# A change to a kernel

A Trainium2 kernel in raw Bass. Each change is traced through the code before it is run; then its result is given, and at the end why.

## The inputs

From the reference program:

~~~python
D_MODEL = 1024
BATCH = 1
SEQ = 2048
DEPTH = 2
DEC_BATCH = 1
DEC_SEQ = 64
PAST_LEN = 2048
CHUNK = 64
HEAD_DIM = 64
QBLK = 128
BRANCH_W = D_MODEL // 2
H_A = BRANCH_W // HEAD_DIM
A_BACK_CHUNKS = 8
A_WINDOW = A_BACK_CHUNKS * CHUNK
A_REL_CLIP = 128
H_B = BRANCH_W // HEAD_DIM
FORGET_BIAS_INIT = 4.0
H_C = BRANCH_W // HEAD_DIM
KV_C = max(1, H_C // 4)
C_WINDOW = 128
C_BACK_CHUNKS = C_WINDOW // CHUNK
H_D = BRANCH_W // HEAD_DIM
H_IDX = 4
D_IDX = 64
TOPK_MAX = 256
NUM_BUCKETS = 32
T5_MAX_DISTANCE = 128
NORM_EPS = 1e-6
NEG_INF = -1e30
N_AB = DEPTH - DEPTH // 2
N_CD = DEPTH // 2
D_A = H_A * HEAD_DIM
D_B = H_B * HEAD_DIM
D_C = H_C * HEAD_DIM
D_D = H_D * HEAD_DIM
D_MIX = D_A + D_B
AB_SIZES = (D_A, D_A, D_A, D_A, D_B, D_B, D_B, D_B, H_B)
CD_SIZES = (D_C, KV_C * HEAD_DIM, KV_C * HEAD_DIM, D_C, D_D, HEAD_DIM, HEAD_DIM, H_IDX * D_IDX, D_IDX, H_IDX, D_D)
P_AB = sum(AB_SIZES)
P_CD = sum(CD_SIZES)
kernel_name = 'hybrid_chunk_stream_encoder_step'
~~~

The reference program's inputs, by name, type and shape:

~~~text
x_prompt: float32 [1, 2048, 1024]
x_sample: float32 [1, 64, 1024]
cache_a_k: float32 [1, 1, 512, 8, 64]
cache_a_v: float32 [1, 1, 512, 8, 64]
cache_b_k: float32 [1, 1, 2048, 8, 64]
cache_b_v: float32 [1, 1, 2048, 8, 64]
cache_b_logf: float32 [1, 1, 2048, 8]
cache_c_k: float32 [1, 1, 128, 2, 64]
cache_c_v: float32 [1, 1, 128, 2, 64]
cache_d_k: float32 [1, 1, 2048, 64]
cache_d_v: float32 [1, 1, 2048, 64]
cache_d_idx: float32 [1, 1, 2048, 64]
norm_g: float32 [2, 1024]
w_in_ab: float32 [1, 1024, 4104]
b_forget: float32 [1, 8]
a_rel_table: float32 [1, 257, 8]
w_out_ab: float32 [1, 1024, 1024]
w_in_cd: float32 [1, 1024, 2756]
sinks_c: float32 [1, 8]
w_out_cd: float32 [1, 1024, 1024]
t5_table: float32 [32, 16]
final_g: float32 [1024]
~~~

## The kernel

This version passes the check below. Parts that the changes do not touch are left out, as marked.

~~~python
import numpy as np
import concourse.bass as bass
from concourse import mybir
from contextlib import ExitStack
F32 = mybir.dt.float32
BF16 = mybir.dt.bfloat16
F32R = mybir.dt.float32r
I32 = mybir.dt.int32
ALU = mybir.AluOpType
ACT = mybir.ActivationFunctionType
AX = mybir.AxisListType
P = 128
D = 1024
KT = D // P
SEQ = 2048
NB = SEQ // P + 1
LAST = NB - 1
ROWS = NB * P
HD = 64
PAIR = 2 * HD
HALF = D // 2
BANK = 512
CHUNK_TILES = BANK // P
TOPK = 256
NIDX = 4
RC = -(-ROWS // BANK)
TUNITS = HALF // P * RC
# ... lines 28 to 33 left out
FIRST_SEL = 2
# ... lines 35 to 51 left out
def allocate(nc, stack, prefix):
# ... lines 53 to 57 left out
    def sb(name, shape, dt=F32):
        return stack.enter_context(nc.sbuf_tensor(f"{prefix}_{name}", shape, dt))
    def ps(name, shape=(P, BANK), dt=F32):
        return stack.enter_context(nc.psum_tensor(f"{prefix}_{name}", list(shape), dt))
    def sem(name):
        sems.append(nc.alloc_semaphore(f"{prefix}_{name}"))
        return sems[-1]
# ... lines 65 to 80 left out
        self.bank = [ps(f"bank{k}") for k in range(4)]
# ... lines 82 to 125 left out
        for lo, hi, bucket in self.d.t5_runs:
# ... lines 127 to 133 left out
        dst, src = self.tile[k][:, h, c0:c1], self.bank[n % 4][:, 0:c1 - c0]
# ... lines 135 to 142 left out
def first_norm(nc, d, h_hi, h_lo):
    with ExitStack() as st:
        sb, ps, sem = allocate(nc, st, "norm1")
        NX = 3
# ... lines 147 to 167 left out
            def _(sp):
                tiles.load(sp)
                sp.dma_start(g[:], d.g1).then_inc(consts, 16)
                sp.dma_start(ident[:], d.ident).then_inc(consts, 16)
                tiles.move(sp)
            @block.scalar
            def _(act):
                def load(b):
                    if b >= NX:
                        act.wait_ge(turned, (b - NX + 1) * G)
                    act.dma_start(x[b % NX][:], d.x[b * P:(b + 1) * P, :]).then_inc(xin[b % NX], 16)
                for b in range(NX):
                    load(b)
                def square(b):
                    act.wait_ge(xin[b % NX], 16 * (b // NX + 1))
                    if b >= 1:
                        act.wait_ge(squared, b)
                    nc.scalar.activation(sq[:], x[b % NX][:], ACT.Square,
                                         accum_out=ss[:, b:b + 1]).then_inc(squared, 1)
                square(0)
                for b in range(NB):
                    if b + 1 < NB:
                        square(b + 1)
                    act.wait_ge(kept, (b + 1) * G)
                    nc.scalar.activation(h_hi[:, :, b * P:(b + 1) * P], h[b % 2][:], ACT.Copy).then_inc(rounded, 1)
                    if b + NX < NB:
                        load(b + NX)
            @block.gpsimd
            def _(pool):
                nc.gpsimd.memset(expo[:], -0.5).then_inc(fixed, 1)
                pool.wait_ge(fixed, 1)
                for b in range(NB):
                    pool.wait_ge(varied, b + 1)
                    nc.gpsimd.tensor_tensor(rstd[:, b:b + 1], var[:, b:b + 1], expo[:], ALU.pow).then_inc(rooted, 1)
                    pool.wait_ge(rooted, b + 1)
                    nc.gpsimd.tensor_tensor(x[b % NX][:], x[b % NX][:], rstd[:, b:b + 1].broadcast_to([P, D]), ALU.mult
                                            ).then_inc(scaled, 1)
            @block.tensor
            def _(pe):
                pe.wait_ge(consts, 32)
                for b in range(NB):
                    pe.wait_ge(scaled, b + 1)
                    for q in range(G):
                        u = b * G + q
                        if u >= 4:
                            pe.wait_ge(kept, u - 3)
                        for k in range(CHUNK_TILES):
                            f = (q * CHUNK_TILES + k) * P
                            last = nc.tensor.transpose(pT[u % 4][:, k * P:(k + 1) * P], x[b % NX][:, f:f + P], ident[:])
                        last.then_inc(turned, 1)
                    for n in pieces_behind(b):
                        tiles.reverse(pe, n)
# ... lines 220 to 255 left out
def project(nc, sems, hT, W, pA, stage, passes, groups, w_view, dests):
    w_in, w_free, mm, ev, stored, passed_sp = sems
    units = [(j, n, c, r) for j, (kind, _) in enumerate(groups) for n, (c, r) in enumerate(group_units(kind))]
    NU = len(units)
# ... lines 260 to 313 left out
def project_semaphores(sem, banks=2):
# ... lines 315 to 317 left out
def project_ab(nc, d, h_hi, h_lo):
    GW = BANK // 2
    PASSES, GROUPS = 2, 4 * HALF // GW
    with ExitStack() as st:
        sb, ps, sem = allocate(nc, st, "ab")
# ... lines 323 to 335 left out
        small, fmm, fz, chain, exped, lned, gated, fsum, fst, wf_split = (sem(n) for n in (
            "small", "f_products", "f_logits", "f_chain", "f_exp", "f_ln", "f_gates", "f_sums", "f_stored", "wf_split"))
# ... lines 338 to 343 left out
        chunks = [(c, min(BANK, ROWS - c)) for c in range(0, ROWS, BANK)]
# ... lines 345 to 348 left out
        NU = len(units)
# ... lines 350 to 426 left out
            def _(pool):
                pool.wait_ge(fst, 48)
                pool.wait_ge(fsum, 2)
                for x, line in enumerate((az, seq_s)):
                    if x:
                        pool.wait_ge(nf_out, 32)
                    nc.gpsimd.tensor_copy(z[:].bitcast(F32R), line[:]).then_inc(nf_split, 1)
                    pool.wait_ge(nf_split, 2 * x + 1)
                    nc.gpsimd.tensor_tensor(line[:], line[:], z[:], ALU.subtract).then_inc(nf_split, 1)
                    pool.wait_ge(nf_split, 2 * x + 2)
                    pool.dma_start(d.nf[x, 0], z[:]).then_inc(nf_out, 16)
                    pool.dma_start(d.nf[x, 1], line[:]).then_inc(nf_out, 16)
                pool.wait_ge(nf_out, 64)
# ... lines 440 to 469 left out
            def _(act):
                act.wait_ge(small, 48)
                nc.scalar.activation(wf_hi[:], wf[:], ACT.Copy).then_inc(wf_split, 1)
                round_group(act, 0, 0)
                act.wait_ge(chain, 1)
                nc.scalar.activation(az[:], az[:], ACT.Exp, scale=-1.0).then_inc(exped, 1)
                act.wait_ge(exped, 1)
                nc.scalar.activation(az[:], az[:], ACT.Ln, bias=1.0).then_inc(lned, 1)
                evacuate(act, (0,), True, lambda eng, i, j: None if isinstance(i, int) else round_group(eng, i, j))
# ... lines 479 to 500 left out
HEADS = 8
GROUP = BANK // P
BAND = 4
BIAS_ORDER = (0, 1, 2, 3, 4, 0, 1, 2, 4, 0, 2, 3, 4, 0, 1, 3, 4)
class KeyPlan:
    def __init__(self, kind, n_cache):
# ... lines 507 to 509 left out
        self.chunks, self.chunks_of = [], []
# ... lines 511 to 541 left out
        NT = len(self.chunks)
# ... lines 543 to 546 left out
        AHEAD = 5
        due = [mine[0] - AHEAD for mine in self.chunks_of]
        self.early = [u for u in range(len(self.units)) if due[u] <= 0]
        self.max_at = [[] for _ in range(NT)]
        self.rows_at = [[] for _ in range(NT)]
# ... lines 552 to 565 left out
        order = [("bias", 0, x) for x in range(2)] if kind == "A" else []
# ... lines 567 to 575 left out
        self.order = order
# ... lines 577 to 580 left out
        for t, i0, n, at in pieces:
# ... lines 582 to 592 left out
def attention_by_keys(nc, d, kind, q_src, k_src, v_src, ck_src, cv_src, n_cache, out_dst):
    plan = KeyPlan(kind, n_cache)
    NT, NU = len(plan.chunks), len(plan.units)
    SHIFT = HD
    FORGET = HD + 2
    AUX = HD + 4 if kind == "B" else FORGET
    VW = HD + 1
    with ExitStack() as st:
        sb, ps, sem = allocate(nc, st, "att" + kind)
        pair = range(2)
        ident = sb("ident", [P, P])
        if kind == "B":
            identb, tri, tri_t = (sb(n, [P, P], BF16) for n in ("identb", "tri", "tri_t"))
# ... lines 606 to 613 left out
        q_b = [sb(f"q_b{j}", [AUX, ROWS], F32R) for j in pair]
# ... lines 615 to 621 left out
        ident_r = sb("ident_r", [P, P], F32R)
        NPT = 4
        pt = [sb(f"pt{k}", [P, BANK]) for k in range(NPT)]
        mx = [sb(f"mx{k}", [P, GROUP, 8]) for k in pair]
        nm = [sb(f"nm{k}", [P, GROUP, 1]) for k in pair]
        shift = [sb(f"shift{k}", [P, GROUP, FORGET], F32R) for k in pair]
# ... lines 628 to 630 left out
        p_s = [ps(f"p_s{k}") for k in pair]
        p_t = [ps(f"p_t{k}") for k in range(3)]
        p_o = [ps(f"p_o{k}") for k in pair]
        p_x = ps("p_x")
# ... lines 635 to 641 left out
        row_turned, row_kept, bias_turned, bias_kept, bias_laid, t_biased = (sem(n) for n in (
            "row_turned", "row_kept", "bias_turned", "bias_kept", "bias_laid", "t_biased"))
# ... lines 644 to 721 left out
        with nc.Block() as block:
            @block.sync
            def _(sp):
                sp.dma_start(ident[:], d.ident).then_inc(consts, 16)
                if kind == "B":
                    for dst, src in ((identb, d.identb), (tri, d.tri), (tri_t, d.tri_t)):
                        sp.dma_start(dst[:], src).then_inc(consts, 16)
                for h in range(HEADS):
                    if kind == "A":
                        bias_loads(sp, h)
                    for n in range(ITEMS):
                        item_loads(sp, h, n)
                        if n == 1 and kind == "B":
                            forget_loads(sp, h)
                    if h % 2 == 1 and h >= 3:
                        store(sp, h // 2 - 1)
                store(sp, HEADS // 2 - 1)
                sp.wait_ge(o_stored, 16 * (HEADS // 2))
            @block.gpsimd
            def _(pool):
                pool.wait_ge(fixed, FIXED)
                for h in range(HEADS):
                    value_loads(pool, h)
                    split_keys(pool, h, 0)
                    split_keys(pool, h, 2)
                    if kind == "A":
                        j = h % 2
                        pool.wait_ge(bias_kept, 2 * h + 2)
                        at = BAND + 1
                        while at < len(BIAS_ORDER):
                            n = 1
                            while at + n < len(BIAS_ORDER) and BIAS_ORDER[at + n] == BIAS_ORDER[at] + n:
                                n += 1
                            first = BIAS_ORDER[at]
                            done = nc.gpsimd.tensor_copy(bias_t[j][:, at * P:(at + n) * P], bias_t[j][:, first * P:(first + n) * P])
                            at += n
                        done.then_inc(bias_laid, 1)
# ... lines 759 to 795 left out
                def shift_row(u):
                    blocks, g = plan.units[u][1], plan.use["row", u]
                    pe.wait_ge(shifted, u + 1)
                    bank_free(pe, g)
                    for i in range(len(blocks)):
                        done = nc.tensor.matmul(p_s[g % 2][0:FORGET, i * P:(i + 1) * P], shift[u % 2][:, i, :], ident_r[:],
                                                start=(i == 0), stop=(i + 1 == len(blocks)))
                    done.then_inc(row_turned, 1)
# ... lines 804 to 894 left out
                def keep_row(u):
                    h, blocks = plan.units[u]
                    g = plan.use["row", u]
                    w = len(blocks) * P
                    act.wait_ge(row_turned, u + 1)
                    nc.scalar.activation(q_b[h % 2][SHIFT:FORGET, blocks[0] * P:blocks[0] * P + w],
                                         p_s[g % 2][SHIFT:FORGET, 0:w], ACT.Copy).then_inc(row_kept, 1)
# ... lines 902 to 922 left out
            def _(dve):
# ... lines 924 to 962 left out
                def add_bias(c):
                    h = plan.units[plan.chunks[c][0]][0]
                    if c == plan.first_of_head[h]:
                        dve.wait_ge(bias_laid, h + 1)
                    if c >= NST:
                        dve.wait_ge(exped, c - NST + 1)
                    dve.wait_ge(t_done, c + 1)
                    for at, n, x in plan.bias_runs(c):
                        done = nc.vector.tensor_tensor(s_t[c % NST][:, at * P:(at + n) * P], p_t[c % 3][:, at * P:(at + n) * P],
                                                       bias_t[h % 2][:, x * P:(x + n) * P], ALU.add)
                    done.then_inc(t_biased, 1)
                def output(u):
                    h, blocks = plan.units[u]
                    n, p = len(blocks), h // 2
                    view = p_x[:].rearrange("p (i c) -> p i c", c=P)
# ... lines 978 to 1023 left out
class BlockPlan:
    def __init__(self, kind, n_cache):
# ... lines 1026 to 1029 left out
        self.chunks, self.chunks_of = [], []
        for u, (b, x) in enumerate(self.units):
# ... lines 1032 to 1040 left out
            for i, nth, a, n, is_near in mine:
# ... lines 1042 to 1044 left out
                self.fills[-1][1].append(len(self.parts))
                self.parts.append((u, i, nth, a, n, is_near, CHUNK_TILES - room))
                room -= n
            self.parts_of.append(range(begin, len(self.parts)))
            self.fills_of.append(range(fill, len(self.fills)))
# ... lines 1050 to 1055 stand in the diff
        due = [mine[0] - AHEAD for mine in self.chunks_of]
        self.early = [u for u in range(len(self.units)) if due[u] <= 0]
        self.fills_at = [[] for _ in range(NT)]
        self.rows_at = [[] for _ in range(NT)]
        self.masks_at = [[] for _ in range(NT)]
# ... lines 1061 to 1065 left out
        for u in range(len(self.early), len(self.units)):
            begin = max(due[u - 1], 0)
            steps = due[u] - begin
# ... lines 1069 to 1075 stand in the diff
                for s in range(steps):
                    self.masks_at[begin + s] += turn[len(turn) * s // steps:len(turn) * (s + 1) // steps]
                if b not in self.early_blocks:
                    self.blocks_at[max(due[u - 3], 0)].append(b)
                    self.split_at[max(min(due[u - 3] + 2, begin - 1), 0)].append(b)
                    self.near_at[due[u]].append(b)
        self.turn_at = [[] for _ in range(NT + 2)]
        for u, mine in enumerate(self.chunks_of):
            self.turn_at[mine[-1] + 2].append(u)
        order = [("mask", b, k) for b in self.early_blocks for k in turns(b)]
        for n, u in enumerate(self.early):
            order += [("fill", f) for f in self.fills_of[u]]
            if n:
# ... lines 1089 to 1096 stand in the diff
        self.last_part = [self.fills[f][1][-1] for f in range(len(self.fills))]
def attention_by_blocks(nc, d, kind, q_first, key_srcs, out_dst):
    n_cache = {"C": 1, "D": SEQ // P}[kind]
    plan = BlockPlan(kind, n_cache)
    NT, NU = len(plan.chunks), len(plan.units)
    NK = {"C": 2, "D": 1}[kind]
    SHIFT = HD
    AUX = HD + 2
    VW = HD + 1
    NQ, NPT, NST, NMASK, NES = 3, 4, 3, 3, 8
    with ExitStack() as st:
        sb, ps, sem = allocate(nc, st, "att" + kind)
        pair, kvs = range(2), range(NK)
        ident = sb("ident", [P, P])
        ident_r = sb("ident_r", [P, P], F32R)
# ... lines 1112 to 1120 left out
        q_b = [sb(f"q_b{k}", [AUX, HEADS, P], F32R) for k in range(NQ)]
# ... lines 1122 to 1124 left out
        pt = [sb(f"pt{k}", [P, BANK]) for k in range(NPT)]
        s_t = [sb(f"s_t{k}", [P, BANK]) for k in range(NST)]
        junk = [sb(f"junk{k}", [P, BANK], BF16) for k in pair]
        mx = [sb(f"mx{k}", [P, GROUP, 8]) for k in pair]
        nm = [sb(f"nm{k}", [P, GROUP, 1]) for k in pair]
        shift = [sb(f"shift{k}", [P, GROUP, AUX], F32R) for k in pair]
# ... lines 1131 to 1133 left out
        if kind == "C":
# ... lines 1135 to 1137 left out
            total = [sb(f"total{k}", [P, GROUP, 1]) for k in pair]
        else:
            identb = sb("identb", [P, P], BF16)
            msk = [sb(f"msk{k}", [P, ROWS], BF16) for k in range(NMASK)]
# ... lines 1142 to 1149 stand in the diff
         mask_turned, mask_kept, near_q, near_k, scored, part_done, negated, shifted, row_turned, row_kept, t_done, t_biased,
         exped, valued, o_kept, turned, inverted, o_out, sink_less, sink_out, sinks_set) = (sem(n) for n in (
            "consts", "fixed", "ident_kept", "bias_turned", "bias_kept", "key_rounded", "key_split", "v_in", "q_rounded",
            "q_copied", "q_split", "mask_turned", "mask_kept", "near_q", "near_k", "scored", "part_done", "negated", "shifted",
# ... lines 1154 to 1157 left out
        mask_in = [sem(f"mask_in{k}") for k in range(NMASK)]
# ... lines 1159 to 1162 left out
        chunks_of_block = lambda b: range(plan.chunks_of[2 * b][0], plan.chunks_of[2 * b + 1][-1] + 1)
# ... lines 1164 to 1175 left out
        def query_loads(sp, b):
            if b >= 2:
                sp.wait_ge(q_split, b - 1)
            for half in (slice(0, HD), slice(HD, P)):
                for odd in range(2):
                    src = d.qg2[q_first:q_first + TUNITS].rearrange("(c r) p n -> r p c n", r=RC)[
# ... lines 1182 to 1184 left out
        def mask_loads(sp, b):
# ... lines 1186 to 1190 left out
            src = d.adm2[:, (1 - b) * P:2 * P] if b < FIRST_SEL else d.select[b, :, 0:w]
            sp.dma_start(msk[b % NMASK][:, 0:w], src).then_inc(mask_in[b % NMASK], 16)
# ... lines 1193 to 1195 left out
        def value_loads(pool, g):
            prompt, own, cached = key_srcs(g)[2:]
            pool.dma_start(v[g][:, 0:LAST, 0:HD], prompt).then_inc(v_in, 16)
# ... lines 1199 to 1206 stand in the diff
                    pe.wait_ge(row_kept, last[1] + 1)
                else:
                    pe.wait_ge(mask_kept, plan.masks_before[last[1]] + last[2] + 1)
        with nc.Block() as block:
            @block.sync
            def _(sp):
                sp.dma_start(ident[:], d.ident).then_inc(consts, 16)
                sp.dma_start(bias[:], (d.bias_c if kind == "C" else d.bias_d).rearrange("h p n -> p h n")).then_inc(consts, 16)
# ... lines 1215 to 1237 left out
            def _(pool):
                def prepare(b):
# ... lines 1240 to 1243 left out
                    if kind == "D":
                        w, x = plan.tiles[b] * P, off(b) * P
                        pool.wait_ge(mask_in[b % NMASK], 16 * (b // NMASK + 1))
                        if b >= 2:
                            pool.wait_ge(part_done, plan.parts_of[2 * b - 3][-1] + 1)
                        nc.gpsimd.tensor_tensor(
                            near[b % 2][:, :, x:2 * P], bias[:, :, x:2 * P],
                            msk[b % NMASK][:, w - 2 * P + x:w].unsqueeze(1).broadcast_to([P, HEADS, 2 * P - x]), ALU.add
                            ).then_inc(near_q, 1)
# ... lines 1253 to 1259 stand in the diff
                            near_t[b % 2][:, n], bias_t[:, n],
                            msk_t[b % 2][:, t * P:(t + 1) * P].unsqueeze(1).broadcast_to([P, HEADS, P]), ALU.add)
                    done.then_inc(near_k, 1)
# ... lines 1263 to 1268 left out
                def subtract_sinks(u):
                    pool.wait_ge(negated, 2 * u + 1)
                    if u >= 2:
                        pool.wait_ge(sink_out, u - 1)
                    nc.gpsimd.tensor_tensor(sunk[u % 2][:], nm[u % 2][:], sink[:, u % 2 * GROUP:(u % 2 + 1) * GROUP].unsqueeze(2),
                                            ALU.add).then_inc(sink_less, 1)
# ... lines 1275 to 1278 left out
                        add_near(b)
                if kind == "C":
                    for u in plan.early:
                        subtract_sinks(u)
                for c in range(NT):
                    for b in plan.blocks_at[c]:
                        prepare(b)
                    if kind == "D":
                        for b in plan.near_at[c]:
                            add_near(b)
                    if kind == "C":
                        for u in plan.rows_at[c]:
                            subtract_sinks(u)
            @block.tensor
            def _(pe):
                def operands(x, b, t):
                    g = group(x)
                    if b < LAST or t == n_cache:
                        k0 = t if b < LAST else LAST
                        return k_a[g], k_b[g], k0
# ... lines 1299 to 1305 stand in the diff
                            done = nc.tensor.transpose(bank[:, y * P:(y + 1) * P], bias[:, h, col:col + P], ident[:])
                        done.then_inc(bias_turned, 1)
                def turn_masks(b, k):
                    g = plan.use["mask", b, k]
                    if k == 0:
                        pe.wait_ge(mask_in[b % NMASK], 16 * (b // NMASK + 1))
# ... lines 1312 to 1318 stand in the diff
                    u, parts = plan.fills[f]
                    b, x = plan.units[u]
                    s, bank = b % NQ, plan.use["fill", f]
                    if f == plan.fills_of[u][0]:
                        pe.wait_ge(q_split, b + 1)
# ... lines 1324 to 1329 left out
                    for m in parts:
                        _, i, nth, a, n, _, at = plan.parts[m]
                        cut = n_cache if b == LAST and a < n_cache < a + n else a + n
                        runs.append((i, a, cut - a, at))
                        if cut < a + n:
                            runs.append((i, cut, a + n - cut, at + cut - a))
# ... lines 1336 to 1342 stand in the diff
                def shift_row(u):
                    g = plan.use["row", u]
# ... lines 1345 to 1351 stand in the diff
                    u, t = plan.chunks[c]
                    b, x = plan.units[u]
# ... lines 1354 to 1366 stand in the diff
                    first, last = plan.chunks_of[u][0], plan.chunks_of[u][-1]
                    if c == first and u >= 2:
# ... lines 1369 to 1372 left out
                    pe.wait_ge(exped, c + 1)
# ... lines 1374 to 1379 left out
                def turn(u):
# ... lines 1381 to 1383 left out
                    for i in range(GROUP):
                        done = nc.tensor.transpose(p_x[:, i * P:i * P + VW], o_t[u % 2][:, i * P:(i + 1) * P], ident[0:VW, 0:VW])
# ... lines 1386 to 1398 left out
                shift_row(plan.early[-1])
                pe.wait_ge(bias_kept, 4)
                scores(0)
                scores(1)
# ... lines 1403 to 1414 stand in the diff
                for u in plan.turn_at[NT] + plan.turn_at[NT + 1]:
                    turn(u)
            @block.scalar
            def _(act):
                def round_keys(m):
                    g, n = items[m]
                    act.wait_ge(raw_in[m % 2], 32 * (m // 2 + 1))
                    hi, w = ((k_a, ROWS), (c_a, n_cache * P))[n]
                    nc.scalar.activation(hi[g][:], raw[m % 2][:, 0:w], ACT.Copy).then_inc(key_rounded, 1)
                def round_queries(b):
                    act.wait_ge(q_in[b % 2], 64 * (b // 2 + 1))
                    if b >= NQ:
                        act.wait_ge(t_done, chunks_of_block(b - NQ)[-1] + 1)
                    nc.scalar.activation(q_a[b % NQ][:], q_raw[b % 2][:], ACT.Copy, scale=HD ** -0.5).then_inc(q_rounded, 1)
                def keep_mask(b, k):
                    g = plan.use["mask", b, k]
# ... lines 1431 to 1455 stand in the diff
                        act.wait_ge(turned, u - 1)
                    nc.scalar.activation(o_t[u % 2][:], p_o[u % 2][0:VW, :], ACT.Copy).then_inc(o_kept, 1)
# ... lines 1458 to 1466 left out
                for u in plan.early:
                    keep_row(u)
                    if kind == "C":
# ... lines 1470 to 1483 stand in the diff
            @block.vector
            def _(dve):
                def split_keys(m):
                    g, n = items[m]
                    hi, lo, w = ((k_a, k_b, ROWS), (c_a, c_b, n_cache * P))[n]
# ... lines 1489 to 1491 left out
                def split_queries(b):
                    s = b % NQ
                    dve.wait_ge(q_copied, b + 1)
                    nc.vector.scalar_tensor_tensor(q_a[s][HD:P], q_raw[b % 2][HD:P], HD ** -0.5, q_a[s][HD:P].bitcast(F32),
                                                   ALU.mult, ALU.subtract).then_inc(q_split, 1)
# ... lines 1497 to 1503 stand in the diff
                    u, parts = plan.fills[f]
                    b, x = plan.units[u]
                    bank = plan.use["fill", f]
                    dve.wait_ge(scored, f + 1)
                    for m in parts:
                        _, i, nth, a, n, is_near, at = plan.parts[m]
                        h = x * GROUP + i
                        if is_near and kind == "D":
                            if m == plan.parts_of[u][-1] - GROUP + 1:
                                dve.wait_ge(near_q, b + 1)
                            src = near[b % 2][:, h, (2 - n) * P:2 * P]
                        elif is_near:
                            src = bias[:, h, (2 - n) * P:2 * P]
                        else:
                            if m == plan.parts_of[u][0]:
                                dve.wait_ge(mask_in[b % NMASK], 16 * (b // NMASK + 1))
                            src = msk[b % NMASK][:, a * P:(a + n) * P]
# ... lines 1521 to 1527 stand in the diff
                    hi, lo = (shift[u % 2][:, :, SHIFT + x:SHIFT + x + 1] for x in range(2))
                    cols = mx[u % 2][:, :, 0:nths] if kind == "D" else mx[u % 2][:, :, 0:2]
                    dve.wait_ge(part_done, plan.parts_of[u][-1] + 1)
                    if kind == "C" and u >= 2:
# ... lines 1532 to 1536 left out
                    nc.vector.tensor_copy(hi, nm[u % 2][:]).then_inc(negated, 1)
                    dve.wait_ge(negated, 2 * u + 2)
                    nc.vector.tensor_tensor(lo, nm[u % 2][:], hi.bitcast(F32), ALU.subtract).then_inc(shifted, 1)
                def add_bias(c):
# ... lines 1541 to 1548 stand in the diff
                    elif n < 2:
# ... lines 1550 to 1560 stand in the diff
                    dve.wait_ge(turned, u + 1)
                    sums = view[:, :, HD:VW]
                    if kind == "C":
                        dve.wait_ge(sink_out, u + 1)
                        nc.vector.tensor_tensor(total[u % 2][:], sums, e_sink[u % NES][:], ALU.add).then_inc(inverted, 1)
# ... lines 1566 to 1568 left out
                    dve.wait_ge(inverted, 2 * u + 2 if kind == "C" else u + 1)
# ... lines 1570 to 1585 left out
                if kind == "C":
                    for k in pair:
                        nc.vector.tensor_copy(mx[k][:, :, 1:2], sink[:, k * GROUP:(k + 1) * GROUP].unsqueeze(2)).then_inc(sinks_set, 1)
# ... lines 1589 to 1594 left out
                    split_keys(m)
                for u in plan.early:
# ... lines 1597 to 1606 stand in the diff
                    for f in plan.fills_at[c]:
                        reduce(f)
# ... lines 1609 to 1615 left out
def mix_out(nc, d, tag, o_dram, gate_of, w_dram, x_dram, g_dram, hT, rows_dram):
    final = hT is None
    with ExitStack() as st:
        sb, ps, sem = allocate(nc, st, tag)
# ... lines 1620 to 1623 left out
        pair = range(2)
# ... lines 1625 to 1673 left out
        with nc.Block() as block:
# ... lines 1675 to 1738 left out
            def _(pool):
                nc.gpsimd.memset(expo[:], -0.5).then_inc(fixed, 1)
                pool.wait_ge(fixed, 1)
                def gate(n, s):
                    pool.wait_ge(sig[s], n + 1)
                    pool.wait_ge(rows_in[s], n * 48 + 48)
                    nc.gpsimd.tensor_tensor(gt[s][:], gt[s][:], sg[s][:], ALU.mult).then_inc(gated[s], 1)
                    pool.wait_ge(gated[s], n + 1)
                    nc.gpsimd.tensor_tensor(o[s][:], o[s][:], gt[s][:], ALU.mult).then_inc(mixed[s], 1)
                def lead(n, s):
                    if is_first(n, s):
                        gate(0, 0)
                    if not is_last(n, s):
                        gate(*next_block(n, s))
                def trail(n, s):
                    pool.wait_ge(varied[s], n + 1)
                    pool.wait_ge(normed[s], n)
                    nc.gpsimd.tensor_tensor(rstd[s][:], var[s][:], expo[:], ALU.pow).then_inc(rooted[s], 1)
                in_turn(pool, lead, trail)
# ... lines 1758 to 1798 left out
            def _(dve):
# ... lines 1800 to 1804 left out
                def lead(n, s):
                    for q in range(G):
                        dve.wait_ge(m_rounded[s], n * G + q + 1)
                        ks = slice(q * CHUNK_TILES, (q + 1) * CHUNK_TILES)
                        nc.vector.tensor_tensor(m_lo[s][:, ks, :], pM[q][:].rearrange("p (k n) -> p k n", k=CHUNK_TILES),
                                                m_hi[s][:, ks, :].bitcast(F32), ALU.subtract).then_inc(m_kept[s], 1)
                def keep_normed(n, s):
                    for q in range(G):
                        dve.wait_ge(h_turned[s], n * G + q + 1)
                        ks = slice(q * CHUNK_TILES, (q + 1) * CHUNK_TILES)
# ... lines 1815 to 1835 left out
def project_index(nc, d, hT):
    with ExitStack() as st:
        sb, ps, sem = allocate(nc, st, "ix")
        W = [sb("W0", [P, KT, BANK]), sb("W1", [P, KT, VW_W])]
# ... lines 1840 to 1850 left out
            def _(act):
                evacuate(act, (0,), True)
            @block.vector
            def _(dve):
                evacuate(dve, (1,), False)
def index_scores(nc, d, sc):
    with ExitStack() as st:
        sb, ps, sem = allocate(nc, st, "is")
        wi = sb("wi", [P, NB, NIDX])
        adm = sb("adm", [P, P])
        q_raw = [sb(f"q_raw{k}", [P, NIDX, P]) for k in range(2)]
# ... lines 1862 to 1873 stand in the diff
            for h in range(NIDX):
                for a in range(0, b + 1, CHUNK_TILES):
                    w = min(CHUNK_TILES, b + 1 - a)
                    units.append((n, h, a, w, h == NIDX - 1 and a + w == b + 1))
# ... lines 1878 to 1884 left out
        with nc.Block() as block:
            @block.sync
            def _(sp):
# ... lines 1888 to 1905 left out
                sp.wait_ge(k_split, 1)
                for half in halves:
                    sp.dma_start(k_raw[half, 0:SEQ], d.cache_idx).then_inc(k_in, 16)
                for n in range(2, NSEL):
# ... lines 1910 to 1915 stand in the diff
                        pe.wait_ge(k_split, 1 if b < LAST else 2)
                        pe.wait_ge(q_split, n + 1)
                    if u >= 4:
                        pe.wait_ge(relud, u - 3)
                    kh, kl = (kp_hi, kp_lo) if b < LAST or a == LAST else (ks_hi, ks_lo)
# ... lines 1921 to 1927 stand in the diff
                    act.wait_ge(q_in[n % 2], (n // 2 + 1) * 16 * 2 * NIDX)
                    if n >= 2:
                        act.wait_ge(dots, last_of[n - 2] + 1)
                    nc.scalar.activation(q2[n % 2][:], q_raw[n % 2][:], ACT.Copy).then_inc(q_rounded, 1)
                def round_keys(m):
                    act.wait_ge(k_in, (m + 1) * 32)
                    hi, lo, w = keys[m]
                    nc.scalar.activation(hi[:], k_raw[:, 0:w], ACT.Copy).then_inc(k_rounded, 1)
# ... lines 1936 to 1948 left out
            def _(dve):
                def queries(n):
                    dve.wait_ge(q_in[n % 2], (n // 2 + 1) * 16 * 2 * NIDX)
                    dve.wait_ge(q_rounded, n + 1)
                    lo = slice(HD, PAIR)
                    nc.vector.tensor_tensor(q2[n % 2][lo], q_raw[n % 2][lo], q2[n % 2][lo].bitcast(F32), ALU.subtract
                                            ).then_inc(q_split, 1)
                def split_keys(m):
# ... lines 1957 to 1963 stand in the diff
                dve.wait_ge(loaded, 32)
                for u, (n, h, a, w, end) in enumerate(units):
# ... lines 1966 to 1984 left out
def top_k(nc, d, sc, sem, sb):
# ... lines 1986 to 1997 left out
    junk = [sb(f"junk{k}", [P, ROWS], BF16) for k in range(2)]
    rank = sb("rank", [P, ROWS])
    step, counted, signed, sent, order = (sem(n) for n in ("step", "counted", "signed", "sent", "order"))
# ... lines 2001 to 2004 left out
    SETUP = 3 + 1 + N_SIGN
# ... lines 2006 to 2082 left out
        at = SETUP + 32
# ... lines 2084 to 2108 left out
def project_cd(nc, d, hT, sc):
    with ExitStack() as st:
        sb, ps, sem = allocate(nc, st, "cd")
        W = [sb(f"W{j}", [P, KT, BANK]) for j in range(2)]
        stage = [sb(f"stage{s}", [P, BANK]) for s in range(2)]
        scratch = sb("scratch", [P, ROWS], BF16)
        BANKS = 4
# ... lines 2116 to 2128 left out
            def _(sp):
                load(sp)
                send(sp)
# ... lines 2132 to 2163 left out
            def _(dve):
                search(dve)
                masks(dve)
# ... lines 2167 to 2175 left out
def encoder_step(nc, d):
# ... lines 2177 to 2183 left out
    with ExitStack() as st:
        h_hi, h_lo = (st.enter_context(nc.sbuf_tensor(n, [P, KT, ROWS], F32R)) for n in ("h_hi", "h_lo"))
        first_norm(nc, d, h_hi, h_lo)
        project_ab(nc, d, h_hi, h_lo)
    for g, (kind, ck, cv) in enumerate((("A", d.cache_a_k, d.cache_a_v), ("B", d.cache_b_k, d.cache_b_v))):
# ... lines 2189 to 2196 left out
    with ExitStack() as st:
        hT = st.enter_context(nc.sbuf_tensor("hT_cd", [P, KT, ROWS], F32))
# ... lines 2199 to 2261 left out
    row = _np.arange(P)[:, None]
# ... lines 2263 to 2318 left out
~~~

## The check

Each version is built for the chip and then run in the instruction-level simulator with its race detector on. The run must end, and the outputs must be finite and agree with the reference within bounds. A version can fail by a data race, a semaphore race, a deadlock, NaN or inf, wrong values, a read of memory that it has not written, or a refusal by the build. The simulator fills memory that was never written with NaN and refuses most reads of bytes that still belong to an earlier tile.

## Change 1, to the kernel above

~~~diff
--- before.py
+++ after.py
@@ -1050,6 +1050,8 @@
             begin = len(self.chunks)
             self.chunks += [(u, t) for t in range(first, end)]
             self.chunks_of.append(range(begin, len(self.chunks)))
+        self.by_dve = [t >= self.chunks[self.chunks_of[u][-1]][1] - 1 or t % 2 == 1 for u, t in self.chunks]
+        self.biased = [sum(self.by_dve[:c + 1]) for c in range(len(self.chunks))]
         self.tiles = [b + 1 if b < LAST else n_cache + 1 for b in range(NB)]
         NT = len(self.chunks)
         AHEAD = 5
@@ -1069,7 +1071,7 @@
             mine = list(self.fills_of[u])
             for s in range(steps):
                 self.fills_at[begin + s] += mine[len(mine) * s // steps:len(mine) * (s + 1) // steps]
-            self.rows_at[due[u] + 1].append(u)
+            self.rows_at[due[u] + 2].append(u)
             b, x = self.units[u]
             if x == 0:
                 turn = [(b, k) for k in turns(b)]
@@ -1089,8 +1091,8 @@
                 order.append(("row", u - 1))
         order.append(("row", self.early[-1]))
         for c in range(NT):
+            order += [("row", u) for u in self.rows_at[c]]
             order += [("mask", b, k) for b, k in self.masks_at[c]] + [("fill", f) for f in self.fills_at[c]]
-            order += [("row", u) for u in self.rows_at[c]]
         self.use = {x: n for n, x in enumerate(order)}
         self.order = order
         self.masks_before = [sum(len(turns(x)) for x in range(b)) for b in range(NB + 1)]
@@ -1142,8 +1144,8 @@
             msk_t = [sb(f"msk_t{k}", [P, ROWS], BF16) for k in pair]
             near = [sb(f"near{k}", [P, HEADS, 2 * P]) for k in pair]
             near_t = [sb(f"near_t{k}", [P, 2, HEADS, P]) for k in pair]
-        p_s = [ps(f"p_s{k}") for k in pair]
-        p_t = [ps(f"p_t{k}") for k in range(3)]
+        p_s = [ps(f"p_s{k}") for k in range(3)]
+        p_t = [ps(f"p_t{k}") for k in pair]
         p_o = [ps(f"p_o{k}") for k in pair]
         p_x = ps("p_x")
         (consts, fixed, ident_kept, bias_turned, bias_kept, key_rounded, key_split, v_in, q_rounded, q_copied, q_split,
@@ -1199,8 +1201,8 @@
             pool.dma_start(v[g][:, LAST, 0:HD], own).then_inc(v_in, 16)
             pool.dma_start(v_c[g][:, :, 0:HD], cached).then_inc(v_in, 16)
         def bank_free(pe, g):
-            if g >= 2:
-                last = plan.order[g - 2]
+            if g >= 3:
+                last = plan.order[g - 3]
                 if last[0] == "fill":
                     pe.wait_ge(part_done, plan.last_part[last[1]] + 1)
                 elif last[0] == "row":
@@ -1253,7 +1255,7 @@
                 def add_near(b):
                     pool.wait_ge(mask_kept, plan.masks_before[b + 1])
                     if b >= 2:
-                        pool.wait_ge(t_biased, chunks_of_block(b - 2)[-1] + 1)
+                        pool.wait_ge(t_biased, plan.biased[chunks_of_block(b - 2)[-1]])
                     for n in range(2 - off(b)):
                         t = plan.tiles[b] - 1 - n
                         done = nc.gpsimd.tensor_tensor(
@@ -1299,7 +1301,7 @@
                     return c_a[g], c_b[g], t
                 def turn_bias():
                     for n in range(4):
-                        bank = (p_t + [p_x])[n]
+                        bank = (p_t + p_o)[n]
                         for y in range(4):
                             h = n % 2 * 4 + y
                             col = (1 - n // 2) * P
@@ -1312,7 +1314,7 @@
                     bank_free(pe, g)
                     tiles = range(k * CHUNK_TILES, min((k + 1) * CHUNK_TILES, plan.tiles[b]))
                     for n, t in enumerate(tiles):
-                        done = nc.tensor.matmul(p_s[g % 2][:, n * P:(n + 1) * P], msk[b % NMASK][:, t * P:(t + 1) * P], identb[:],
+                        done = nc.tensor.matmul(p_s[g % 3][:, n * P:(n + 1) * P], msk[b % NMASK][:, t * P:(t + 1) * P], identb[:],
                                                 start=(n == 0), stop=(n + 1 == len(tiles)))
                     done.then_inc(mask_turned, 1)
                 def fill(f):
@@ -1336,7 +1338,7 @@
                     for y, (i, a, n, at) in enumerate(runs):
                         h = x * GROUP + i
                         hi, lo, k0 = operands(x, b, a)
-                        out, ks = p_s[bank % 2][:, at * P:(at + n) * P], slice(k0 * P, (k0 + n) * P)
+                        out, ks = p_s[bank % 3][:, at * P:(at + n) * P], slice(k0 * P, (k0 + n) * P)
                         nc.tensor.matmul(out, q_a[s][:, h, :], hi[:, ks], start=(y == 0), stop=False)
                         done = nc.tensor.matmul(out, q_b[s][:, h, :], lo[:, ks], start=False, stop=(y + 1 == len(runs)))
                     done.then_inc(scored, 1)
@@ -1345,7 +1347,7 @@
                     pe.wait_ge(shifted, u + 1)
                     bank_free(pe, g)
                     for i in range(GROUP):
-                        done = nc.tensor.matmul(p_s[g % 2][0:AUX, i * P:(i + 1) * P], shift[u % 2][:, i, :], ident_r[:],
+                        done = nc.tensor.matmul(p_s[g % 3][0:AUX, i * P:(i + 1) * P], shift[u % 2][:, i, :], ident_r[:],
                                                 start=(i == 0), stop=(i + 1 == GROUP))
                     done.then_inc(row_turned, 1)
                 def scores(c):
@@ -1354,13 +1356,20 @@
                     s, hs = b % NQ, slice(x * GROUP, (x + 1) * GROUP)
                     if c == plan.chunks_of[u][0]:
                         pe.wait_ge(row_kept, u + 1)
-                    if c >= 3:
-                        pe.wait_ge(t_biased, c - 2)
+                    if c >= 2 and plan.by_dve[c - 2]:
+                        pe.wait_ge(t_biased, plan.biased[c - 2])
+                    elif c >= 2:
+                        pe.wait_ge(exped, c - 1)
                     hi, lo, k0 = operands(x, b, t)
                     ks = slice(k0 * P, (k0 + 1) * P)
-                    out = p_t[c % 3][:].rearrange("p (h n) -> p h n", n=P)
+                    out = p_t[c % 2][:].rearrange("p (h n) -> p h n", n=P)
                     nc.tensor.matmul(out, hi[:, ks], q_a[s][:, hs, :], start=True, stop=False)
-                    nc.tensor.matmul(out, lo[:, ks], q_b[s][:, hs, :], start=False, stop=True).then_inc(t_done, 1)
+                    done = nc.tensor.matmul(out, lo[:, ks], q_b[s][:, hs, :], start=False, stop=plan.by_dve[c])
+                    if not plan.by_dve[c]:
+                        pe.wait_ge(mask_kept, plan.masks_before[b + 1])
+                        done = nc.tensor.matmul(out, identb[:], msk_t[b % 2][:, t * P:(t + 1) * P].unsqueeze(1).broadcast_to([P, GROUP, P]),
+                                                start=False, stop=True)
+                    done.then_inc(t_done, 1)
                 def values(c):
                     u, t = plan.chunks[c]
                     b, x = plan.units[u]
@@ -1403,12 +1412,12 @@
                 for c in range(NT):
                     if c + 2 < NT:
                         scores(c + 2)
+                    for u in plan.rows_at[c]:
+                        shift_row(u)
                     for b, k in plan.masks_at[c]:
                         turn_masks(b, k)
                     for f in plan.fills_at[c]:
                         fill(f)
-                    for u in plan.rows_at[c]:
-                        shift_row(u)
                     values(c)
                     for u in plan.turn_at[c]:
                         turn(u)
@@ -1431,25 +1440,29 @@
                     w = min(BANK, plan.tiles[b] * P - k * BANK)
                     act.wait_ge(mask_turned, plan.masks_before[b] + k + 1)
                     if b >= 2:
-                        act.wait_ge(t_biased, chunks_of_block(b - 2)[-1] + 1)
+                        act.wait_ge(t_biased, plan.biased[chunks_of_block(b - 2)[-1]])
                         act.wait_ge(near_k, b - 1)
-                    nc.scalar.activation(msk_t[b % 2][:, k * BANK:k * BANK + w], p_s[g % 2][:, 0:w], ACT.Copy).then_inc(mask_kept, 1)
+                    nc.scalar.activation(msk_t[b % 2][:, k * BANK:k * BANK + w], p_s[g % 3][:, 0:w], ACT.Copy).then_inc(mask_kept, 1)
                 def keep_row(u):
                     b, x = plan.units[u]
                     g = plan.use["row", u]
                     act.wait_ge(row_turned, u + 1)
                     nc.scalar.activation(q_b[b % NQ][SHIFT:AUX, x * GROUP:(x + 1) * GROUP, :],
-                                         p_s[g % 2][SHIFT:AUX, :].rearrange("p (h n) -> p h n", n=P), ACT.Copy).then_inc(row_kept, 1)
+                                         p_s[g % 3][SHIFT:AUX, :].rearrange("p (h n) -> p h n", n=P), ACT.Copy).then_inc(row_kept, 1)
                 def exp_sinks(u):
                     act.wait_ge(sink_less, u + 1)
                     if u >= NES:
                         act.wait_ge(o_out, u - NES + 1)
                     nc.scalar.activation(e_sink[u % NES][:], sunk[u % 2][:], ACT.Exp).then_inc(sink_out, 1)
                 def exponent(c):
-                    act.wait_ge(t_biased, c + 1)
+                    if plan.by_dve[c]:
+                        act.wait_ge(t_biased, plan.biased[c])
+                    else:
+                        act.wait_ge(t_done, c + 1)
                     if c >= NPT:
                         act.wait_ge(valued, c - NPT + 1)
-                    nc.scalar.activation(pt[c % NPT][:], s_t[c % NST][:], ACT.Exp).then_inc(exped, 1)
+                    src = s_t[plan.biased[c] % NST] if plan.by_dve[c] else p_t[c % 2]
+                    nc.scalar.activation(pt[c % NPT][:], src[:], ACT.Exp).then_inc(exped, 1)
                 def keep(u):
                     act.wait_ge(valued, plan.chunks_of[u][-1] + 1)
                     if u >= 2:
@@ -1470,14 +1483,14 @@
                         exp_sinks(u)
                 for c in range(NT):
                     exponent(c)
+                    for u in plan.rows_at[c]:
+                        keep_row(u)
+                        if kind == "C":
+                            exp_sinks(u)
                     for b in plan.blocks_at[c]:
                         round_queries(b)
                     for b, k in plan.masks_at[c]:
                         keep_mask(b, k)
-                    for u in plan.rows_at[c]:
-                        keep_row(u)
-                        if kind == "C":
-                            exp_sinks(u)
                     if c >= 1 and plan.chunks[c - 1][0] != plan.chunks[c][0]:
                         keep(plan.chunks[c - 1][0])
                 keep(NU - 1)
@@ -1497,7 +1510,7 @@
                 def keep_bias():
                     for n in range(4):
                         dve.wait_ge(bias_turned, n + 1)
-                        bank = (p_t + [p_x])[n]
+                        bank = (p_t + p_o)[n]
                         nc.vector.tensor_copy(bias_t[:, n // 2, n % 2 * 4:n % 2 * 4 + 4, :],
                                               bank[:].rearrange("p (h n) -> p h n", n=P)).then_inc(bias_kept, 1)
                 def reduce(f):
@@ -1521,7 +1534,7 @@
                         if m >= 2:
                             dve.wait_ge(part_done, m - 1)
                         nc.vector.tensor_tensor_reduce(
-                            out=junk[m % 2][:, 0:n * P], in0=p_s[bank % 2][:, at * P:(at + n) * P], in1=src, scale=1.0,
+                            out=junk[m % 2][:, 0:n * P], in0=p_s[bank % 3][:, at * P:(at + n) * P], in1=src, scale=1.0,
                             scalar=LOWEST, op0=ALU.add, op1=ALU.max, accum_out=mx[u % 2][:, i, nth:nth + 1]).then_inc(part_done, 1)
                 def negate(u):
                     nths = 1 + max(plan.parts[m][2] for m in plan.parts_of[u])
@@ -1541,8 +1554,9 @@
                     u, t = plan.chunks[c]
                     b, x = plan.units[u]
                     n, hs = plan.tiles[b] - 1 - t, slice(x * GROUP, (x + 1) * GROUP)
-                    if c >= NST:
-                        dve.wait_ge(exped, c - NST + 1)
+                    y = plan.biased[c]
+                    if y > NST:
+                        dve.wait_ge(exped, plan.biased.index(y - NST) + 1)
                     dve.wait_ge(t_done, c + 1)
                     if kind == "C":
                         src = bias_t[:, n, hs, :]
@@ -1550,11 +1564,10 @@
                         dve.wait_ge(near_k, b + 1)
                         src = near_t[b % 2][:, n, hs, :]
                     else:
-                        if t == 0:
-                            dve.wait_ge(mask_kept, plan.masks_before[b + 1])
+                        dve.wait_ge(mask_kept, plan.masks_before[b + 1])
                         src = msk_t[b % 2][:, t * P:(t + 1) * P].unsqueeze(1).broadcast_to([P, GROUP, P])
                     view = lambda ap: ap.rearrange("p (h n) -> p h n", n=P)
-                    nc.vector.tensor_tensor(view(s_t[c % NST][:]), view(p_t[c % 3][:]), src, ALU.add).then_inc(t_biased, 1)
+                    nc.vector.tensor_tensor(view(s_t[y % NST][:]), view(p_t[c % 2][:]), src, ALU.add).then_inc(t_biased, 1)
                 def output(u):
                     b, x = plan.units[u]
                     view = p_x[:].rearrange("p (i c) -> p i c", c=P)
@@ -1597,10 +1610,11 @@
                     for f in plan.fills_of[u]:
                         reduce(f)
                     negate(u)
-                add_bias(0)
-                add_bias(1)
+                for c in range(2):
+                    if plan.by_dve[c]:
+                        add_bias(c)
                 for c in range(NT):
-                    if c + 2 < NT:
+                    if c + 2 < NT and plan.by_dve[c + 2]:
                         add_bias(c + 2)
                     for b in plan.split_at[c]:
                         split_queries(b)
@@ -1862,12 +1876,12 @@
         q2 = [sb(f"q2_{k}", [P, NIDX, P], F32R) for k in range(2)]
         k_raw = sb("k_raw", [P, RC * BANK])
         kp_hi, ks_hi = sb("kp_hi", [P, ROWS], F32R), sb("ks_hi", [P, SEQ], F32R)
-        kp_lo, ks_lo = sb("kp_lo", [HD, ROWS], F32R), sb("ks_lo", [HD, SEQ], F32R)
+        kp_lo, ks_lo = sb("kp_lo", [P, ROWS], F32R), sb("ks_lo", [P, SEQ], F32R)
         rl = [sb(f"relu{k}", [P, BANK]) for k in range(3)]
         pD = [ps(f"pD{k}") for k in range(4)]
         loaded, dots, relud, summed, masked = (sem(n) for n in ("loaded", "dots", "relud", "summed", "masked"))
-        k_in, k_rounded, k_split, q_rounded, q_split = (sem(n) for n in (
-            "k_in", "k_rounded", "k_split", "q_rounded", "q_split"))
+        k_in, k_rounded, k_split, q_rounded, q_split, cleared = (sem(n) for n in (
+            "k_in", "k_rounded", "k_split", "q_rounded", "q_split", "cleared"))
         q_in = [sem(f"q_in{k}") for k in range(2)]
         units = []
         for n, b in enumerate(SEL_BLOCKS):
@@ -1910,6 +1924,7 @@
                     queries(n)
             @block.tensor
             def _(pe):
+                pe.wait_ge(cleared, 2)
                 for u, (n, h, a, w, _) in enumerate(units):
                     b = SEL_BLOCKS[n]
                     if u == first_of[n]:
@@ -1921,7 +1936,11 @@
                     ks = slice(a * P, (a + w) * P)
                     out = pD[u % 4][:, 0:w * P]
                     nc.tensor.matmul(out, q2[n % 2][:, h, :], kh[:, ks], start=True, stop=False)
-                    nc.tensor.matmul(out, q2[n % 2][0:HD, h, :], kl[:, ks], start=False, stop=True).then_inc(dots, 1)
+                    nc.tensor.matmul(out, q2[n % 2][:, h, :], kl[:, ks], start=False, stop=True).then_inc(dots, 1)
+            @block.gpsimd
+            def _(pool):
+                nc.gpsimd.memset(kp_lo[HD:P, :].bitcast(F32), 0.0).then_inc(cleared, 1)
+                nc.gpsimd.memset(ks_lo[HD:P, :].bitcast(F32), 0.0).then_inc(cleared, 1)
             @block.scalar
             def _(act):
                 def queries(n):
@@ -1957,7 +1976,7 @@
                     dve.wait_ge(k_in, (m + 1) * 32)
                     dve.wait_ge(k_rounded, m + 1)
                     hi, lo, w = keys[m]
-                    nc.vector.tensor_tensor(lo[:], k_raw[0:HD, 0:w], hi[0:HD].bitcast(F32), ALU.subtract
+                    nc.vector.tensor_tensor(lo[0:HD], k_raw[0:HD, 0:w], hi[0:HD].bitcast(F32), ALU.subtract
                                             ).then_inc(k_split, 1)
                 split_keys(0)
                 queries(0)
~~~

### Trace

**Step 1. Hunks in order.**
- BlockPlan: new `by_dve` and `biased`; `rows_at` index goes from `due[u] + 1` to `due[u] + 2`; in `order`, rows now precede masks and fills.
- PSUM: `p_s` 2 to 3 banks, `p_t` 3 to 2; total stays 3+2+2+1 = 8. `bank_free` distance becomes 3.
- `add_near`, `keep_mask`: `t_biased` thresholds through `biased`.
- `turn_bias`/`keep_bias`: banks `p_t + p_o`.
- `turn_masks`, `fill`, `shift_row`, `keep_row`, `reduce`: `g % 3`.
- `scores`: `p_t[c % 2]`, new waits, a third matmul `identb` x `msk_t` for chunks not by_dve.
- PE loop: `shift_row` before masks and fills. ACT loop: `keep_row` and `exp_sinks` before `round_queries` and `keep_mask`.
- `exponent`: source is `s_t` or `p_t`. `add_bias`: slot `y % NST`; calls are conditional.
- `index_scores`: `kp_lo`, `ks_lo` grow to 128 partitions, gpsimd memsets, semaphore `cleared`, full-K second matmul.

**Step 2. Counts of `biased`.** For kind D, block 4 has tiles 0..4: t = 0 and 2 are not by_dve, while 1, 3, 4 are. The last two tiles are always by_dve, so every `n < 2` tile keeps `near_t`. For kind C, `bias_t[:, n, hs, :]` is filled for `n // 2` in 0..1, so a unit has at most two tiles and all are by_dve. `identb` is therefore not named in C. `exped` for reuse of an `s_t` slot: `plan.biased.index(y - NST)` is the first chunk with that count, which is the by_dve chunk itself. This count is sound.

**Step 3. `p_t` reuse.** `scores(2)` waits for chunk 0: `biased[0]` when DVE consumed it, otherwise `exped >= 1`. A middle call in kind D, c = 18 with chunk 16 not by_dve, waits `exped >= 17`, the increment of `exponent(16)`. Both readers of a bank are covered.

**Step 4. The mask matmul.** It computes identb.T @ mask, [P,P] by [P,4,P], 512 columns, one bank, start=False after the bank's own start=True. Both operands are bf16 in SBUF. Can `msk_t[b % 2]` be overwritten by block b+2 while PE reads it? `keep_mask` waits for the last chunk of block b in `t_biased`; that chunk is by_dve and its DVE add waited `t_done`. The Trainium skill's TensorE page says matmuls complete in program order, so the earlier reads are finished. Closed.

**Step 5. Index scores.** The partition 64..127 rows of both lo tensors are zeroed before PE starts, through `cleared >= 2`; the DVE writes only `lo[0:HD]`. The upper half of `q2` is finite, so its product is zero. DVE and Pool write disjoint partitions. PE's `k_split` wait remains. Values hold.

**Step 6. Row order and `negate`.** PE at trip c now runs `shift_row(u)` before `fill(f)`. `shift_row` needs `shifted` from `negate(u)`. Where the DVE loop calls `negate` is in left-out lines (after `reduce(f)`), so this point stays undecided. PE order and `plan.order` do agree with each other.

**Step 7. ACT order against Pool order, kind C.** ACT at trip c:
`exponent(c)`; then for u in `rows_at[c]`: `keep_row(u)`, `exp_sinks(u)`; then for b in `blocks_at[c]`: `round_queries(b)`.
Pool at trip c: for b in `blocks_at[c]`: `prepare(b)`; then for u in `rows_at[c]`: `subtract_sinks(u)`.
`exp_sinks` has `act.wait_ge(sink_less, u + 1)`, and only `subtract_sinks(u)` increments that. Do the two lists ever share a trip?

Chunks in C: units 0 and 1 have one each, later units two. First chunks: u=0:0, 1:1, 2:2, 3:4, 4:6, 5:8, 6:10, 7:12. With AHEAD = 5, `due` is 1, 3, 5, 7 for u = 4, 5, 6, 7. Early units are 0..3.
- `rows_at[due[u] + 2]`: u=4 at 3, u=5 at 5, u=6 at 7.
- `blocks_at[due[2b - 3]]`: b=4 (u=8) at due[5] = 3; b=5 at due[7] = 7.

So trip 3 holds row 4 and block 4, and trip 7 holds row 6 and block 5. Under the old `due[u] + 1`, rows fell on 2, 4, 6 and ACT did the queries first; both safeguards have gone.

**Step 8. Does `prepare(b)` wait on `round_queries(b)`?** The head of `prepare` is left out. The printed lines still bind it. `split_queries` waits only `q_copied, b + 1` yet reads `q_a[s][HD:P]`, which `round_queries` writes. The increment of `q_copied` must therefore follow `q_rounded`, or the passing version would race. No printed ACT function increments `q_copied` (`round_queries` increments only `q_rounded`), and Pool's `prepare(b)` is called in kind C, where its printed D branch does nothing. Its left-out head is the place for that copy, so it waits for `q_rounded >= b + 1`.

**Step 9. Following trip 3.** ACT finishes `exponent(3)`, `keep_row(4)`, and stands at `exp_sinks(4)` waiting `sink_less >= 5`. Pool has done `subtract_sinks` for units 0..3, so the value is 4, and stands in `prepare(4)` waiting `q_rounded >= 5`. ACT's `round_queries(4)` comes behind `exp_sinks(4)`. Neither moves. ACT and Pool take their streams in order, so nothing passes the waits. Could block 4 be prepared early, in the preamble? `round_queries(4)` needs `t_done` of block 1's chunks (`b >= NQ`), scored only from `scores(2)` on, inside the loop. Even then block 5 meets row 6 at trip 7 the same way.

**Step 10. Remaining places.** `turn_bias` uses `p_o` before any `values`; `scores(0)` waits `bias_kept >= 4`, so those banks are read out first. In kind D there is no `exp_sinks`, so `keep_row` first is harmless to this chain: it needs only `row_turned`.

**Step 11. Weighing.** The banks, the counts and the index change hold. The cycle ACT `exp_sinks(4)` -> Pool `subtract_sinks(4)` behind `prepare(4)` -> ACT `round_queries(4)` occurs on every schedule in kind C, resting on an inferred but well-constrained wait in `prepare`. The undecided `negate` placement could only add another hang. The forecast is a deadlock in attention C.

Verdict before the run: it deadlocks (chance of passing: 10 in 100).

### Result

The version deadlocked.

~~~text
DeadlockException: Deadlock detected!
simulate(): machine quiescent with 16 timeline(s) still parked — deadlock:
  Core 0: PL waits for ACT, ACT waits for PL.
  The program has branches, so an instruction said to be still to come may never run.
  Core 0: PL is stuck at I-22841 (TensorScalarPtr, kernel.py:1244): attC_q_rounded (Sem108) is 4 and must be >= 5. ACT I-24222 (Activation, kernel.py:1437) would add 1, but comes 2 instructions after I-24219, where ACT is stuck; 12 more instructions would add to it.
  Core 0: ACT is stuck at I-24219 (Activation, kernel.py:1456): attC_sink_less (Sem129) is 4 and must be >= 5. PL I-22844 (TensorTensor, kernel.py:1275) would add 1, but comes 2 instructions after I-22841, where PL is stuck; 29 more instructions would add to it.
  Core 0: SP is stuck at I-22720 (DMACopy, kernel.py:1197): attC_o_out (Sem128) is 2 a
~~~

## Trying a fix

Step 9 found it: ACT stands in `exp_sinks(4)` with `sink_less` at 4 of 5, Pool in `prepare(4)` with `q_rounded` at 4 of 5. Pool must issue `subtract_sinks` before `prepare`, which keeps the change's early `keep_row`. The SP line is cut.

~~~diff
--- before.py
+++ after.py
@@ -1284,4 +1284,7 @@
                         subtract_sinks(u)
                 for c in range(NT):
+                    if kind == "C":
+                        for u in plan.rows_at[c]:
+                            subtract_sinks(u)
                     for b in plan.blocks_at[c]:
                         prepare(b)
@@ -1289,7 +1292,4 @@
                         for b in plan.near_at[c]:
                             add_near(b)
-                    if kind == "C":
-                        for u in plan.rows_at[c]:
-                            subtract_sinks(u)
             @block.tensor
             def _(pe):
~~~

In trip 3 Pool and ACT now both take row 4 before block 4, and in trip 7 row 6 before block 5, so the cycle is gone. Pool may now wait on `negated` ahead of `prepare`. ACT had passed `keep_row(4)`, so `negate(4)` had already run. No count or space total changes. Kind D, with its mask matmul and new bank order, may still hide a fault if it ran later. Chance of passing: 83 in 100.

The patched version passed the check.

The pass confirms that the crossed order of rows and blocks was the fault, and that kind D and the index scores hide no second one here; the patched version was not run on a chip. The patch cures the fault and keeps every hunk of the change. On shared trips `prepare` now stands behind the `negated` wait of `subtract_sinks`; ACT's new order requires this in any case, since `round_queries(b)` there follows `exp_sinks(u)`. Restoring ACT's old order would also uncross these two streams (not run), but would give up the early `keep_row`.

## Why change 1 failed

The deciding rule is that crossed waits on two in-order streams never resolve. The PSUM page of the Trainium skill calls the ScalarE and GpSimdE queues strict FIFO.

Before the change ACT took the queries ahead of the rows, in Pool's order, so the two could not cross even on a shared trip.

A chip would hang too (not run), since its semaphores obey the same unmet counts.

The trace in hindsight. The forecast was right. Steps 7 and 9 decided it and hold: the first set the two loop orders side by side on shared trips, the second closed the cycle.

Step 8 inferred the wait in the left-out head of `prepare`; the message confirms it. Step 6 left the place of `negate` in the DVE loop open. ACT stood past `keep_row(4)`, so for that row `negate` had already run. The patched version keeps the new PE row order, leaves DVE alone and passes, so `negate` causes no hang in the simulator.

To carry over. When a change reorders calls in one engine's loop or moves them to another trip, list the calls in order on each engine that exchanges semaphores with it, and check for crossed waits, within a trip and between trips.
